# A change to a kernel

A Trainium2 kernel in raw Bass. Each change is traced through the code before it is run; then its result is given, and at the end why.

## The inputs

From the reference program:

~~~python
D_MODEL = 1024
BATCH = 1
SEQ = 2048
DEPTH = 2
DEC_BATCH = 1
DEC_SEQ = 64
PAST_LEN = 1024
CHUNK = 64
Q_BLOCK = 128
EPS = 1e-6
ROPE_BASE = 10000.0
MLA_HEADS = 8
QK_NOPE = 64
QK_ROPE = 32
V_HEAD = 64
Q_LORA = 384
KV_LORA = 256
M_HEADS = 4
M_DK = 64
M_DV = 128
G_HEADS = 8
G_DK = 128
G_DV = 128
CONV_W = 4
MIX_A = MLA_HEADS * V_HEAD + M_HEADS * M_DV
MIX_C = G_HEADS * G_DV
G_CONV_CH = 2 * G_HEADS * G_DK + G_HEADS * G_DV
IN_A_SIZES = (Q_LORA, KV_LORA, QK_ROPE, M_HEADS * M_DK, M_HEADS * M_DK, M_HEADS * M_DV,
              M_HEADS, M_HEADS, M_HEADS * M_DV, MIX_A)
IN_C_SIZES = (G_CONV_CH, G_HEADS, G_HEADS, MIX_C)
IN_A_DIM = sum(IN_A_SIZES)
IN_C_DIM = sum(IN_C_SIZES)
kernel_name = 'hybrid_mla_mlstm_gdn_stream_step'
~~~

## The kernel

This version passes the check below. Parts that the changes do not touch are left out, as marked.

~~~python
from contextlib import ExitStack
import concourse.bass as bass
from concourse import mybir
F32 = mybir.dt.float32
ALU = mybir.AluOpType
ACT = mybir.ActivationFunctionType
AXX = mybir.AxisListType.X
P = 128
D = 1024
SEQ = 2048
DEC = 64
PAST = 1024
KD = D // P
NT = SEQ // P
# ... lines 15 to 21 left out
GH, GD, GC = 8, 128, 3072
# ... lines 23 to 31 left out
class Chain:
    def __init__(self, eng, sem, per_round=0):
        self.eng, self.sem, self.n, self.base, self.k = eng, sem, per_round, 0, 0
    def round(self, t):
        assert self.k in (0, self.n), (self.k, self.n)
        self.base, self.k = t * self.n, 0
    def link(self, ins):
        self.k += 1
        ins.then_inc(self.sem, 1)
        self.eng.wait_ge(self.sem, self.base + self.k)
# ... lines 42 to 53 left out
        self.nc, self.K, self.layer = nc, K, layer
# ... lines 55 to 63 left out
    def load(self, sp, w, b):
        sp.dma_start(self.gate[:, :], b[2 * D:3 * D].partition_broadcast(2)).then_inc(self.bias_in, 16)
        for j in range(3):
            sp.dma_start(self.w[j][:, :, :], w[:, j * D:(j + 1) * D].rearrange("(k p) n -> p k n", p=P)).then_inc(self.w_in[j], 16)
# ... lines 68 to 88 left out
        nc, K, ch, mt = self.nc, self.K, Chain(dve, self.own), self.mt
# ... lines 90 to 104 left out
        ch.link(nc.vector.tensor_tensor(K["scale"][:, self.layer, :, :], mt[:, 8:16, :],
                                        K["cols"][:, g0:g0 + 8].unsqueeze(2).broadcast_to([P, 8, 2]), ALU.mult))
def setup(nc, io, sc, K):
    with ExitStack() as ctx:
        def sb(name, shape):
            return ctx.enter_context(nc.sbuf_tensor(name, shape, F32))
# ... lines 111 to 116 left out
        consts_in, vec_in, bcast_in, cols_done, cols_out, silu_t, silu_done, own, zeroed, zero_set, pad_stored = (
            nc.alloc_semaphore(f"p0_{n}") for n in
            ("consts_in", "vec_in", "bcast_in", "cols_done", "cols_out", "silu_t", "silu_done", "own", "zeroed",
             "zero_set", "pad_stored"))
# ... lines 121 to 185 left out
        for dst, c0 in ((wk, 0), (wv, DN)):
            sp.dma_start(dst[:, k, :].rearrange("p (h d) -> p h d", d=DN),
                         w[k * P:(k + 1) * P, :, c0:c0 + DN]).then_inc(loaded, 16)
def project_a(nc, io, sc, K):
    with ExitStack() as ctx:
        def sb(name, shape):
            return ctx.enter_context(nc.sbuf_tensor("a_" + name, shape, F32))
        def sem(name):
            return nc.alloc_semaphore("a_" + name)
# ... lines 195 to 201 left out
        junk = sb("junk", [P, D])
# ... lines 203 to 210 left out
        qT = sb("qT", [DQ, H, P])
        kT = sb("kT", [DQ, H, P])
# ... lines 213 to 216 left out
        pst = [ctx.enter_context(nc.psum_tensor(f"a_pst{i}", [P, 4, P], F32)) for i in range(2)]
# ... lines 218 to 232 left out
        act_own, dve_own = sem("act_own"), sem("dve_own")
# ... lines 234 to 298 left out
            def claim(name, t):
                b, c = slot(name, t)
                if later(c - 1):
                    pe.wait_ge(freed[b], c - 1)
                return bank[b], filled[b]
# ... lines 304 to 386 left out
            def take(name, t):
                b, c = slot(name, t)
                act.wait_ge(filled[b], c)
                return bank[b], freed[b]
# ... lines 391 to 455 left out
            def take(name, t):
                b, c = slot(name, t)
                dve.wait_ge(filled[b], c)
                return bank[b], freed[b]
# ... lines 460 to 529 left out
def project_past(nc, io, sc, K):
    with ExitStack() as ctx:
        def sb(name, shape):
            return ctx.enter_context(nc.sbuf_tensor("b_" + name, shape, F32))
        def sem(name):
            return nc.alloc_semaphore("b_" + name)
# ... lines 536 to 540 left out
        kT = sb("kT", [DQ, H, PAST])
        v = sb("v", [P, NP, H * DV])
        mod = Modulation(nc, ctx, K, "b_", 1)
        pst, psr, psv, psk = (ctx.enter_context(nc.psum_tensor(f"b_ps{i}", [P, 512], F32)) for i in range(4))
# ... lines 545 to 606 left out
def attend(nc, io, sc, K):
    with ExitStack() as ctx:
        def sb(name, shape):
            return ctx.enter_context(nc.sbuf_tensor("c_" + name, shape, F32))
        def sem(name):
            return nc.alloc_semaphore("c_" + name)
        HALF = 8
        kT = sb("kT", [DQ, H, SEQ + DEC])
# ... lines 615 to 620 left out
        sums = [sb(f"sums{u}", [P, H, 2]) for u in range(2)]
# ... lines 622 to 626 left out
        pst = [ctx.enter_context(nc.psum_tensor(f"c_pst{i}", [P, 4, P], F32)) for i in range(2)]
# ... lines 628 to 634 left out
        scored, expd, part_max, row_max, masked = (
            sem(n) for n in ("scored", "expd", "part_max", "row_max", "masked"))
# ... lines 637 to 644 left out
        tiles = {t: -(-keys[t] // P) for t in order}
# ... lines 646 to 728 left out
            def scores(s):
                t, h = head(s)
                n, k = rows(t), at(t)
                if t == TS:
                    pe.wait_ge(s_keys_in[h], 32)
                elif h == 0 and t % 4 == 0:
                    pe.wait_ge(keys_in[t // 4], 16)
                if h == 0:
                    pe.wait_ge(q_in[k % 2], 16 * (k // 2 + 1))
                for i in range(pieces[t]):
                    if before_at[s, i]:
                        pe.wait_ge(expd, before_at[s, i])
                    c0, c1 = i * HALF * P, min((i + 1) * HALF * P, keys[t])
                    for a in range(c0, c1, 512):
                        b = min(a + 512, c1)
                        o = place[s, i] * HALF * P + a - c0
                        mm = nc.tensor.matmul(ps[:n, o:o + b - a], q[k % 2][:, h, :n],
                                              kT[:, h, col0[t] + a:col0[t] + b], start=True, stop=True)
                    mm.then_inc(scored, 1)
# ... lines 748 to 888 left out
def mlstm(nc, io, sc, K):
    with ExitStack() as ctx:
        def sb(name, shape):
            return ctx.enter_context(nc.sbuf_tensor("m_" + name, shape, F32))
        def sem(name):
            return nc.alloc_semaphore("m_" + name)
        w_out = sb("w_out", [P, KD, D])
        gate = sb("gate", [P, 2, D])
        qk = [sb(f"qk{u}", [P, 512]) for u in range(2)]
# ... lines 898 to 913 left out
        sq = sb("sq", [P, MH, P])
        ex = [sb(f"ex{u}", [P, 16]) for u in range(2)]
        qT = sb("qT", [MK, MH, P])
        kT = sb("kT", [MK, MH, P])
# ... lines 918 to 937 left out
        ident, upto, after, negm, ones = (K["consts"][:, j, :] for j in (0, 1, 2, 4, 6))
# ... lines 939 to 949 left out
        def claim(pe, name, t):
            b, c = at(name, t)
            if later(c - 1):
                pe.wait_ge(freed[b], c - 1)
            return bank[b], filled[b]
        def take(eng, name, t):
            b, c = at(name, t)
            eng.wait_ge(filled[b], c)
            return bank[b], freed[b]
        def used(eng, name, t):
            b, c = at(name, t)
            eng.wait_ge(freed[b], c)
# ... lines 962 to 1139 left out
        def _(act):
# ... lines 1141 to 1144 left out
            def split_heads(dst, o, n, free, scale=1.0):
                nc.scalar.activation(dst[:, 0:MH:2, :n], by_head(o[0:MK, 0:2 * P], n), ACT.Copy, scale=scale)
                nc.scalar.activation(dst[:, 1:MH:2, :n], by_head(o[MK:P, 0:2 * P], n), ACT.Copy,
                                     scale=scale).then_inc(free, 1)
# ... lines 1149 to 1159 left out
            def body(t, u, i, nxt):
# ... lines 1161 to 1166 left out
                for h in range(MH):
                    ins = nc.scalar.activation(e[:n, h, :n], e[:n, h, :n], ACT.Exp, bias=g[u][:n, h:h + 1])
# ... lines 1169 to 1176 left out
        def _(dve):
# ... lines 1178 to 1209 left out
            def residual(t, u, half):
# ... lines 1211 to 1218 left out
                ins = nc.vector.tensor_tensor(xo[:n, c], xo[:n, c], x[u][:n, c], ALU.add)
# ... lines 1220 to 1289 left out
def project_c(nc, io, sc, K):
    with ExitStack() as ctx:
        def sb(name, shape):
            return ctx.enter_context(nc.sbuf_tensor("d_" + name, shape, F32))
        def sem(name):
            return nc.alloc_semaphore("d_" + name)
        NB = GC // P
        W = 4 * P
# ... lines 1298 to 1301 left out
        hT = [sb(f"hT{u}", [P, KD, W]) for u in range(2)]
        past = [sb(f"past{s}", [P, 3, NB]) for s in range(2)]
        prow = sb("prow", [3 * NB, P])
        xb = [sb(f"xb{u}", [P, 3 + W]) for u in range(2)]
# ... lines 1306 to 1312 stand in the diff
        pst = [ctx.enter_context(nc.psum_tensor(f"d_pst{i}", [P, 4, P], F32)) for i in range(2)]
        bank = [ctx.enter_context(nc.psum_tensor(f"d_bank{i}", [P, 512], F32)) for i in range(3)]
        tok = [ctx.enter_context(nc.psum_tensor(f"d_tok{i}", [P, 4, P], F32)) for i in range(2)]
        psc = ctx.enter_context(nc.psum_tensor("d_psc", [P, 512], F32))
        filled = [sem(f"filled{b}") for b in range(3)]
        freed = [sem(f"freed{b}") for b in range(3)]
        turned = [sem(f"turned{b}") for b in range(2)]
        turned_out = [sem(f"turned_out{b}") for b in range(2)]
# ... lines 1321 to 1326 stand in the diff
        tailT, tail_out, tail_stored = sem("tailT"), sem("tail_out"), sem("tail_stored")
        x_in = sem("x_in")
# ... lines 1329 to 1331 left out
        ident, ones = (K["consts"][:, CONST_NAMES.index(n), :] for n in ("ident", "ones"))
        parts = [(c, c + 4 * P) for c in range(0, GC, 4 * P)] + [(GC, W_C)]
        w_sem = [sem(f"w_in{j}") for j in range(len(parts))]
        ROUNDS = [[TS]] + [list(range(r, r + 4)) for r in range(0, NT, 4)]
# ... lines 1336 to 1342 left out
        work, late = [Item("norm", 0), Item("x", 0)], []
        def put_block(r, b):
            turn = Item("turn", r, b)
# ... lines 1346 to 1377 left out
        turns = [w for w in work if w.kind == "turn"]
        xs_items = [w for w in work if w.kind == "x"]
        norms = [w for w in work if w.kind == "norm"]
        zs = [w for w in work if w.kind == "z"]
        banked = [w for w in work if w.kind in ("block", "z", "ab")]
        for group in (blocks, turns, xs_items, norms, zs):
            for k, w in enumerate(group):
                w.k = k
        for k, w in enumerate(banked):
            w.bank, w.held = k % 3, k // 3 + 1
# ... lines 1388 to 1400 stand in the diff
        block = ctx.enter_context(nc.Block())
        @block.sync
        def _(sp):
            sp.dma_start(prow[:, :], io["state_gdn_conv"].rearrange("j (b p) -> (j b) p", p=P)).then_inc(past_in, 16)
            for j, (c0, c1) in enumerate(parts):
                if j >= 2:
                    sp.wait_ge(w_sem[j - 2], 16)
                sp.dma_start(w_in[:, :, c0:c1], io["c_w_in"][:, c0:c1].rearrange("(k p) n -> p k n", p=P)).then_inc(w_sem[j], 16)
# ... lines 1409 to 1419 left out
                    dst = sc["g_qT" if w.a < GH else "g_kT"][t0:t0 + w.tiles, :, w.a % GH, 0:w.n]
# ... lines 1421 to 1432 left out
        def _(pool):
# ... lines 1434 to 1440 left out
            for w in work:
# ... lines 1442 to 1448 left out
                elif w.kind == "block":
# ... lines 1450 to 1455 left out
                    nc.gpsimd.tensor_copy(xb[u][:, 0:3], ends).then_inc(headed, 1)
                    pool.wait_ge(freed[w.bank], w.held)
# ... lines 1458 to 1468 stand in the diff
            pe.wait_ge(past_in, 16)
            nc.tensor.transpose(psc[:, 0:3 * NB], prow[:, :], ident[0:3 * NB, 0:3 * NB]).then_inc(pastT, 1)
            for w in work:
                n = w.n
                if w.kind in ("block", "z", "ab"):
                    if w.r == 0:
                        pe.wait_ge(w_sem[w.a // 4 if w.kind == "block" else -1], 16)
# ... lines 1476 to 1493 left out
                elif w.kind in ("z", "ab"):
                    c0, width = (GC + 16 + w.b * 512, 512) if w.kind == "z" else (GC, 16)
                    for k in range(KD):
                        mm = nc.tensor.matmul(o[:n, 0:width], hT[w.r % 2][:, k, w.a * P:w.a * P + n],
                                              w_in[:, k, c0:c0 + width], start=(k == 0), stop=(k == KD - 1))
                    mm.then_inc(filled[w.bank], 1)
                elif w.kind == "turn":
                    if w.a >= GH:
                        u = w.v % 2
                        pe.wait_ge(silu_done, w.k + 1)
                        if w.v >= 2:
                            pe.wait_ge(turned_out[u], w.v // 2)
# ... lines 1506 to 1512 stand in the diff
                        else:
                            pe.wait_ge(past_set, 1)
                        if tails:
# ... lines 1516 to 1526 stand in the diff
                    if w.r > 0:
                        pe.wait_ge(tail_out, 1)
                    nc.tensor.transpose(psc[0:3 * NB, 0:P], past[SAMPLE if w.r == 0 else PROMPT][:, :, :].rearrange("p j b -> p (j b)"),
# ... lines 1530 to 1535 stand in the diff
                if w.kind == "norm":
# ... lines 1537 to 1539 left out
                    nc.scalar.activation(xn[:n, :], x[:n, :], ACT.Square, scale=float(D) ** -0.5,
                                         accum_out=xs[:n, 0:1]).then_inc(x_squared, 1)
                    act.wait_ge(x_squared, w.k + 1)
                elif w.kind == "x":
                    s = SAMPLE if w.r == 0 else PROMPT
                    for k in range(KD):
                        if k % 4 == 0:
                            act.wait_ge(xT_done, 2 * w.k + 1 + k // 4)
                        ins = nc.scalar.activation(hT[w.r % 2][:, k, w.a * P:w.a * P + n], pst[k // 4][:, k % 4, :n],
                                                   ACT.Identity, bias=K["shift"][:, 1, k, s:s + 1],
                                                   scale=K["scale"][:, 1, k, s:s + 1])
                        if k % 4 == 3:
                            ins.then_inc(hT_done, 1)
                elif w.kind == "block":
# ... lines 1554 to 1558 left out
                    nc.scalar.activation(xb[u][:, 3:3 + w.w], bank[w.bank][:, 0:w.w], ACT.Copy).then_inc(freed[w.bank], 1)
                    act.wait_ge(convolved, w.k + 1)
                    if w.k >= 1:
                        act.wait_ge(silu_done, w.k)
                    nc.scalar.activation(th[:, 0:w.w], cv[:, 0:w.w], ACT.Tanh).then_inc(tanhed, 1)
                elif w.kind == "z":
# ... lines 1565 to 1568 left out
                    nc.scalar.activation(tz[:n, :], bank[w.bank][:n, :], ACT.Tanh, scale=0.5).then_inc(z_tanh, 1)
# ... lines 1570 to 1575 stand in the diff
                elif w.kind == "tails":
# ... lines 1577 to 1580 left out
                    nc.scalar.activation(prow[:, :], psc[0:3 * NB, 0:P], ACT.Copy).then_inc(tail_out, 1)
# ... lines 1582 to 1586 left out
        def _(dve):
# ... lines 1588 to 1592 left out
            for w in work:
# ... lines 1594 to 1601 left out
                elif w.kind == "block":
# ... lines 1603 to 1609 left out
                    for j in range(1, CW):
                        ins = nc.vector.scalar_tensor_tensor(cv[:, 0:w.w], xb[u][:, j:j + w.w], tap[j],
                                                             cv[:, 0:w.w], ALU.mult, ALU.add)
                        if j < CW - 1:
                            ch.link(ins)
                    ins.then_inc(convolved, 1)
                    dve.wait_ge(tanhed, w.k + 1)
                    if w.k >= 2:
# ... lines 1618 to 1629 stand in the diff
                                          psc[:n, c0:c0 + 8 * m].rearrange("p (j e) -> p j e", e=8)[:, :, 0]).then_inc(sums_out, 1)
                elif w.kind == "z":
# ... lines 1632 to 1636 left out
                elif w.kind == "ab":
# ... lines 1638 to 1640 left out
def local(nc, io, sc, K):
    with ExitStack() as ctx:
        def sb(name, shape):
            return ctx.enter_context(nc.sbuf_tensor("l_" + name, shape, F32))
        def sem(name):
            return nc.alloc_semaphore("l_" + name)
        GR = range(2)
        LAG = 9
        NB = 4
# ... lines 1650 to 1664 stand in the diff
        prod = sb("prod", [P, 2048])
# ... lines 1666 to 1670 left out
        u16 = sb("u16", [P, NT + 1, 2 * GH])
# ... lines 1672 to 1692 stand in the diff
            a = i + LAG
            work += [("X32", i), ("E", a), ("TT32", i), ("KK0", a), ("X64", i), ("KK1", a), ("TT64", i), ("qk", a)]
# ... lines 1695 to 1701 stand in the diff
        def claim(pe, name, i):
            k = use[name, i]
            if k >= 8:
                pe.wait_ge(freed[k % 8], k // 8)
            return bank[k % 8], filled[k % 8]
        def done(eng, name, i):
            k = use[name, i]
            eng.wait_ge(filled[k % 8], k // 8 + 1)
        def take(eng, name, i):
            done(eng, name, i)
            return bank[use[name, i] % 8], freed[use[name, i] % 8]
        def used(eng, name, i):
            k = use[name, i]
            eng.wait_ge(freed[k % 8], k // 8 + 1)
        def heads(c):
            return slice(4 * c, 4 * c + 4)
        def view(o, m=P):
            return o[:, :].rearrange("p (h m) -> p h m", m=m)
# ... lines 1720 to 1722 left out
        block = ctx.enter_context(nc.Block())
# ... lines 1724 to 1741 stand in the diff
                b, j = IN_BATCH[i]
                if j == 0 and b >= 2:
                    sp.wait_ge(T_ready, b - 1)
                sp.wait_ge(st_D[i % 2], 64 * (i // 2 + 1))
                sp.dma_start(B[b % 2][j * 32:(j + 1) * 32, 0:SQ * SQ], sc["g_D"][TL[i]]).then_inc(B_in[b % 2], 16)
            def store_batch(b):
                n, m0 = 32 * len(BATCH[b]), 32 * BATCH[b][0]
                sp.wait_ge(T_ready, b + 1)
                sp.dma_start(sc["g_T"][m0:m0 + n, :], T[b % 2][:n, 0:SQ * SQ]).then_inc(st_T, 16)
                sp.wait_ge(TT_ready, b + 1)
                sp.dma_start(sc["g_TTd"][m0:m0 + n, :], TT[:n, :]).then_inc(st_TT, 16)
# ... lines 1753 to 1774 left out
            def next_levels(i):
# ... lines 1776 to 1779 left out
                        load_levels(x)
# ... lines 1781 to 1788 stand in the diff
                if a == 5:
# ... lines 1790 to 1796 stand in the diff
                    gather(a - 1)
                next_levels(i)
# ... lines 1799 to 1806 stand in the diff
                sp.wait_ge(st_D[u], 64 * n)
            for v in range(RING):
                sp.wait_ge(st_out[v], 32 * len(range(v, TILES, RING)))
        @block.tensor
        def _(pe):
            def products(name, i, left, right):
                o, fill = claim(pe, name, i)
                c = int(name[-1])
# ... lines 1815 to 1829 stand in the diff
                pe.wait_ge(lv_in[v], LV * (i // RING + 1))
                used(pe, "KK1", i)
# ... lines 1832 to 1835 left out
                mm.then_inc(fill, 1)
            def level32_out(i):
                v, x = i % RING, Xe[i % 2]
                o, fill = claim(pe, "TT32", i)
# ... lines 1840 to 1845 left out
                o, fill = claim(pe, "T10", i)
# ... lines 1847 to 1850 left out
            def level64(i):
                v = i % RING
                o, fill = claim(pe, "X64", i)
# ... lines 1854 to 1857 left out
                mm.then_inc(fill, 1)
            def level64_out(i):
                v = i % RING
                o, fill = claim(pe, "TT64", i)
                used(pe, "X64", i)
                used(pe, "TT32", i)
                for h in range(GH):
                    mm = nc.tensor.matmul(o[0:64, h * 64:(h + 1) * 64], X64[i % 2][64:128, h, :], TTo[v][64:128, h, 64:128],
                                          start=True, stop=True)
# ... lines 1867 to 1884 stand in the diff
                    level32_out(i)
                elif name == "X64":
# ... lines 1887 to 1890 left out
        def _(act):
            nc.scalar.activation(ea[:, :], K["a_log"], ACT.Exp).then_inc(par_a, 1)
            act.wait_ge(par_d, 1)
            nc.scalar.activation(soft[:, :, :], soft[:, :, :], ACT.Exp, scale=-1.0).then_inc(par_a, 1)
            act.wait_ge(par_a, 2)
            nc.scalar.activation(soft[:, :, :], soft[:, :, :], ACT.Ln, bias=1.0).then_inc(par_a, 1)
            nc.scalar.activation(lr[:, :, :], lr[:, :, :], ACT.Ln).then_inc(par_a, 1)
# ... lines 1898 to 1915 stand in the diff
                    done(act, "T10", i - 2)
                for r, q in PAIRS:
                    ins = nc.scalar.activation(Xe[i % 2][quarter(q), :, :], o[quarter(q), 0:GH * SQ].rearrange(
                        "p (h m) -> p h m", m=SQ), ACT.Copy)
                ins.then_inc(free, 1)
            def level32_out(i):
                o, free = take(act, "T10", i)
                nc.scalar.activation(Tc[i % RING][quarter(1), :, 0:SQ], o[quarter(1), 0:GH * SQ].rearrange(
                    "p (h m) -> p h m", m=SQ), ACT.Copy).then_inc(free, 1)
            def level64(i):
# ... lines 1926 to 1928 left out
                nc.scalar.activation(X64[i % 2][64:128, :, :], view(o, 64)[64:128], ACT.Copy).then_inc(free, 1)
# ... lines 1930 to 1941 stand in the diff
                if b >= 1:
                    act.wait_ge(st_TT, 16 * b)
                nc.scalar.activation(TT[:n, :].rearrange("p (s i) -> p s i", i=SQ),
                                     T[b % 2][:n, 0:SQ * SQ].rearrange("p (i s) -> p s i", s=SQ), ACT.Copy).then_inc(TT_ready, 1)
            for name, i in work:
                if name == "E":
# ... lines 1948 to 1955 stand in the diff
                    level32(i)
                elif name == "TT32":
                    level32_out(i)
                elif name == "X64":
                    level64(i)
                elif name == "TT64":
                    level64_out(i)
                    if i == 12:
# ... lines 1964 to 2005 stand in the diff
            NTH = [P, NT + 1, GH]
            ch.link(nc.vector.tensor_tensor(u16[:, :, 0:GH], K["abb"][:, :, 0:GH], K["dt_b"].unsqueeze(1).broadcast_to(NTH), ALU.add))
            ch.link(nc.vector.tensor_scalar(u16[:, :, GH:], K["abb"][:, :, GH:], -1.0, None, ALU.mult))
            ch.link(nc.vector.tensor_scalar(lr[:, :, :], K["ss"][:, :, GH:], EPS, None, ALU.add))
            nc.vector.scalar_tensor_tensor(soft[:, :, :], u16[:, :, :], -1.0, u16[:, :, :], ALU.mult, ALU.max).then_inc(par_d, 1)
            ch.link(nc.vector.tensor_scalar(K["eq"][:, :, :], K["ss"][:, :, 0:GH], EPS, EPS * GD, ALU.add, ALU.mult))
            dve.wait_ge(par_a, 4)
            ch.link(nc.vector.scalar_tensor_tensor(soft[:, :, :], u16[:, :, :], 0.0, soft[:, :, :], ALU.max, ALU.add))
            nc.vector.scalar_tensor_tensor(lb[:, :, :], soft[:, :, GH:], -1.0, lr[:, :, :], ALU.mult, ALU.subtract).then_inc(par_d, 1)
            ch.link(nc.vector.tensor_tensor(gg[:, :, :], soft[:, :, 0:GH], ea[:, :].unsqueeze(1).broadcast_to(NTH), ALU.mult))
# ... lines 2016 to 2034 stand in the diff
                for i in range(1, 8):
                    w = prod[:n, 0:4 * i * i].rearrange("p (q c j) -> p q c j", c=i, j=i)
                    inv.link(nc.vector.tensor_tensor(
                        w, Tq[:, :, 0:i, 0:i].rearrange("p q j c -> p q c j"),
                        Bq[:, :, 0:i, i].unsqueeze(2).broadcast_to([n, 4, i, i]), ALU.mult))
                    inv.link(nc.vector.tensor_reduce(Tq[:, :, i, 0:i], w, AXX, ALU.add))
            def at_block(a, n, r0, c0, rows_, cols_):
                return a[:n, 0:SQ * SQ].rearrange("p (s i) -> p s i", i=SQ)[:, r0:r0 + rows_, c0:c0 + cols_]
            def contract(n, out, left, right, i, c, j, last=None):
# ... lines 2044 to 2047 left out
                ins = nc.vector.tensor_reduce(out, w, AXX, ALU.add)
# ... lines 2049 to 2058 left out
            def blocks32(b, n, step):
# ... lines 2060 to 2064 left out
                else:
                    contract(n, at_block(T[b % 2], n, 16, 0, 8, 16), at_block(T[b % 2], n, 16, 16, 8, 8), x[:, 0:8, :], 8, 16, 8)
                    contract(n, at_block(T[b % 2], n, 24, 0, 8, 16), at_block(T[b % 2], n, 24, 16, 8, 16), x, 8, 16, 16, T_ready)
            def invert(b, step):
                n = 32 * len(BATCH[b])
                if step == 0:
                    dve.wait_ge(B_in[b % 2], 16 * sum(len(BATCH[x]) for x in range(b % 2, b + 1, 2)))
                    if b >= 2:
                        dve.wait_ge(st_T, 16 * (b - 1))
                        dve.wait_ge(TT_ready, b - 1)
                    blocks8(b, n)
                elif step == 1:
# ... lines 2077 to 2079 left out
            def level32_out(i):
                o, free = take(dve, "TT32", i)
                for r, q in PAIRS:
                    ins = nc.vector.tensor_copy(TTo[i % RING][quarter(r), :, quarter(q)],
                                                o[quarter(r), 0:GH * SQ].rearrange("p (h m) -> p h m", m=SQ))
                ins.then_inc(free, 1)
            def solve(a):
                b, step = (a - 1) // 4, (a - 1) % 4
                if 0 <= b < len(BATCH):
                    invert(b, step)
# ... lines 2090 to 2097 stand in the diff
                solve(a)
            for i in range(13, TILES):
                level32_out(i)
def recur(nc, io, sc, K):
    with ExitStack() as ctx:
        def sb(name, shape):
            return ctx.enter_context(nc.sbuf_tensor("r_" + name, shape, F32))
        def sem(name):
            return nc.alloc_semaphore("r_" + name)
        GR = range(2)
        TILES = NT + 1
# ... lines 2109 to 2111 left out
        kT, qT, TT, aT, z, ke, vb = ([sb(f"{n}{u}", [P, GH, P]) for u in range(2)]
# ... lines 2113 to 2115 left out
        S = [sb(f"S{s}", [P, GH, P]) for s in range(2)]
# ... lines 2117 to 2126 left out
        kT_in, qT_in, TT_in, aT_in, kv_in, z_in, x_in = (
            [sem(f"{n}_in{u}") for u in range(2)] for n in ("kT", "qT", "TT", "aT", "kv", "z", "x"))
# ... lines 2129 to 2134 left out
        sx, nk = K["sx"], K["nk"]
# ... lines 2136 to 2148 left out
        def claim(pe, name, t):
            b = BANK[name]
            if count[name, t] > 1:
                pe.wait_ge(freed[b], count[name, t] - 1)
            return bank[b], filled[b]
        def take(eng, name, t):
            done(eng, name, t)
            return bank[BANK[name]], freed[BANK[name]]
        def done(eng, name, t):
            eng.wait_ge(filled[BANK[name]], count[name, t])
        def used(eng, name, t):
            eng.wait_ge(freed[BANK[name]], count[name, t])
        def heads(c):
            return slice(4 * c, 4 * c + 4)
        def view(o):
            return o[:, :].rearrange("p (h m) -> p h m", m=P)
# ... lines 2165 to 2177 left out
        def _(sp):
# ... lines 2179 to 2239 left out
        def _(pe):
            def products(name, t, c, left, right):
                o, filled_ = claim(pe, f"{name}{c}", t)
                for h in range(4 * c, 4 * c + 4):
                    mm = nc.tensor.matmul(o[:, (h - 4 * c) * P:(h - 4 * c + 1) * P], left(h), right(h), start=True, stop=True)
                mm.then_inc(filled_, 1)
# ... lines 2246 to 2293 left out
        def _(act):
# ... lines 2295 to 2297 left out
            def square_x(t):
# ... lines 2299 to 2302 left out
                nc.scalar.activation(yo[:n, :], x[t % 2][:n, :], ACT.Square, scale=float(D) ** -0.5,
                                     accum_out=fs[:n, 0:1]).then_inc(x2_squared, 1)
            for t in range(TILES):
# ... lines 2306 to 2317 left out
                for h in range(GH):
                    sq = nc.scalar.activation(mix[:, h, :], o_sb[:, h, :], ACT.Square, accum_out=ms[:, h:h + 1])
# ... lines 2320 to 2455 left out
        sc = {"ym": scratch("ym", (T, S_W)), "v": scratch("v", (T, H * DV)), "kT": scratch("kT", (DQ, H, T)),
              "qT": scratch("qT", (DQ, H, T)), "pv": scratch("pv", (PAST, H * DV)),
              "pkT": scratch("pkT", (DQ, H, PAST)), "x1": scratch("x1", (T, D)),
              "mix": scratch("mix", (T, D)), "qkv": scratch("qkv", (SEQ + P, GC)), "z": scratch("z", (T, D)), "gate": scratch("gate", (2, 2, D)),
              "g_T": scratch("g_T", ((NT + 1) * 32, 1024)), "g_TTd": scratch("g_TTd", ((NT + 1) * 32, 1024))}
# ... lines 2461 to 2463 left out
        K = {}
# ... lines 2465 to 2512 left out
    for name, shape in OUTPUTS:
# ... lines 2514 to 2517 left out
~~~

## The check

Each version is built for the chip and then run in the instruction-level simulator with its race detector on. The run must end, and the outputs must be finite and agree with the reference within bounds. A version can fail by a data race, a semaphore race, a deadlock, NaN or inf, wrong values, a read of memory that it has not written, or a refusal by the build. The simulator fills memory that was never written with NaN and refuses most reads of bytes that still belong to an earlier tile.

## Change 1, to the kernel above

~~~diff
--- before.py
+++ after.py
@@ -1306,7 +1306,8 @@
         cv = sb("cv", [P, W])
         th = sb("th", [P, W])
         sl = [sb(f"sl{u}", [P, W]) for u in range(2)]
-        sq = sb("sq", [P, W])
+        sq = [sb(f"sq{u}", [P, W]) for u in range(2)]
+        junk = sb("junk", [P, P])
         ts = [sb(f"ts{u}", [P, 4, P]) for u in range(2)]
         tz = sb("tz", [P, 512])
         zo = sb("zo", [P, 512])
@@ -1321,6 +1322,7 @@
         (past_in, pastT, past_set, past_zero, wconv_half, x_squared, x_mean, x_rstd, x_scaled, xT_done, hT_done) = (
             sem(n) for n in ("past_in", "pastT", "past_set", "past_zero", "wconv_half", "x_squared", "x_mean", "x_rstd",
                              "x_scaled", "xT_done", "hT_done"))
+        act_own = sem("act_own")
         (headed, tailed, convolved, tanhed, silu_done, squared, summed, sums_out, z_tanh, own) = (
             sem(n) for n in ("headed", "tailed", "convolved", "tanhed", "silu_done", "squared", "summed", "sums_out",
                              "z_tanh", "own"))
@@ -1388,13 +1390,12 @@
         for w in blocks:
             w.turn = next(x for x in turns if x.block is w)
         wide = [w for w in turns if w.a < 2 * GH]
+        queries = [w for w in turns if w.a < GH]
         tokens = [w for w in turns if w.a >= GH]
-        for group, name in ((wide, "q"), (tokens, "v")):
-            for k, w in enumerate(group):
-                if name == "q":
-                    w.q = k
-                else:
-                    w.v = k
+        for k, w in enumerate(queries):
+            w.q = k
+        for k, w in enumerate(tokens):
+            w.v = k
         for w in wide:
             w.stored = sum(1 for y in wide if y.k % 2 == w.k % 2 and y.k <= w.k)
         rounds_x = {r: sum(len(ROUNDS[y]) for y in range(r + 1)) for r in range(len(ROUNDS))}
@@ -1458,11 +1459,6 @@
                     pool.wait_ge(headed, w.k + 1)
                     nc.gpsimd.tensor_copy(ends, xb[u][:, w.w:w.w + 3]).then_inc(tailed, 1)
                     pool.wait_ge(tailed, w.k + 1)
-                elif w.kind == "turn" and w.a < 2 * GH:
-                    pool.wait_ge(silu_done, w.k + 1)
-                    if w.q >= 1:
-                        pool.wait_ge(summed, w.q)
-                    nc.gpsimd.tensor_tensor(sq[:, 0:w.w], sl[w.k % 2][:, 0:w.w], sl[w.k % 2][:, 0:w.w], ALU.mult).then_inc(squared, 1)
         @block.tensor
         def _(pe):
             tails = 0
@@ -1506,7 +1502,7 @@
                         for j in range(w.tiles):
                             mm = nc.tensor.transpose(tok[u][:n, j, :], sl[w.k % 2][:, j * n:(j + 1) * n], ident)
                         mm.then_inc(turned[u], 1)
-                    if w.a < 2 * GH:
+                    if w.a < GH:
                         pe.wait_ge(squared, w.q + 1)
                         if w.q >= 1:
                             pe.wait_ge(sums_out, w.q)
@@ -1516,11 +1512,11 @@
                             pe.wait_ge(tail_out, tails)
                         c0 = 256 + w.q % 2 * 32
                         for j in range(w.tiles):
-                            mm = nc.tensor.matmul(psc[:n, c0 + 8 * j:c0 + 8 * j + 8], sq[:, j * n:(j + 1) * n], ones[:, 0:8],
+                            mm = nc.tensor.matmul(psc[:n, c0 + 8 * j:c0 + 8 * j + 8], sq[w.q % 2][:, j * n:(j + 1) * n], ones[:, 0:8],
                                                   start=True, stop=True)
                         mm.then_inc(summed, 1)
                 elif w.kind == "tails":
-                    summed_up = sum(1 for y in wide if work.index(y) < work.index(w))
+                    summed_up = sum(1 for y in queries if work.index(y) < work.index(w))
                     tails += 1
                     pe.wait_ge(sums_out, summed_up)
                     pe.wait_ge(tailed, 1 + max(b.k for b in blocks if (b.r == 0) == (w.r == 0)))
@@ -1530,6 +1526,7 @@
                                         ident).then_inc(tailT, 1)
         @block.scalar
         def _(act):
+            ch = Chain(act, act_own)
             tails = 0
             for w in work:
                 n = w.n
@@ -1570,6 +1567,10 @@
                 elif w.kind == "turn" and w.a >= GH:
                     u = w.v % 2
                     act.wait_ge(turned[u], w.v // 2 + 1)
+                    if w.a < 2 * GH:
+                        for j in range(w.tiles):
+                            t = ROUNDS[w.r][j]
+                            ch.link(nc.scalar.activation(junk[:n, :], tok[u][:n, j, :], ACT.Square, accum_out=K["ss"][:n, t, w.a:w.a + 1]))
                     if w.v >= 2:
                         act.wait_ge(st_t[u], 16 * (w.v // 2))
                     nc.scalar.activation(ts[u][:n, 0:w.tiles, :], tok[u][:n, 0:w.tiles, :], ACT.Copy).then_inc(turned_out[u], 1)
@@ -1618,12 +1619,19 @@
                         last = turns[w.k - 2]
                         if last.a >= GH:
                             dve.wait_ge(turned[last.v % 2], last.v // 2 + 1)
+                        if last.a < GH:
+                            dve.wait_ge(squared, last.q + 1)
                         if last.a < 2 * GH:
-                            dve.wait_ge(squared, last.q + 1)
                             dve.wait_ge(st_s[u], 16 * last.stored)
                     nc.vector.scalar_tensor_tensor(sl[u][:, 0:w.w], th[:, 0:w.w], 1.0, cv[:, 0:w.w],
                                                    ALU.add, ALU.mult).then_inc(silu_done, 1)
-                elif w.kind == "turn" and w.a < 2 * GH:
+                    if w.a < GH:
+                        q = w.turn.q
+                        dve.wait_ge(silu_done, w.k + 1)
+                        if q >= 2:
+                            dve.wait_ge(summed, q - 1)
+                        nc.vector.tensor_tensor(sq[q % 2][:, 0:w.w], sl[u][:, 0:w.w], sl[u][:, 0:w.w], ALU.mult).then_inc(squared, 1)
+                elif w.kind == "turn" and w.a < GH:
                     t0, m, c0 = ROUNDS[w.r][0], w.tiles, 256 + w.q % 2 * 32
                     dve.wait_ge(summed, w.q + 1)
                     nc.vector.tensor_copy(K["ss"][:n, t0:t0 + m, w.a],
@@ -1650,15 +1658,15 @@
         TILES = NT + 1
         RING = 4
         DEEP = LAG + 2
+        LOADS = 3
         TL = [TS] + list(range(NT))
         BATCH = [[0]] + [list(range(b, b + 4)) for b in range(1, TILES, 4)]
         IN_BATCH = {i: (b, j) for b, batch in enumerate(BATCH) for j, i in enumerate(batch)}
         SQ = 32
         FLAT = SQ * SQ + SQ
-        kT, qT, gm, M, aT = ([sb(f"{n}{u}", [P, GH, P]) for u in range(2)] for n in ("kT", "qT", "gm", "M", "aT"))
+        kT, qT = ([sb(f"{n}{v}", [P, GH, P]) for v in range(LOADS)] for n in ("kT", "qT"))
+        M, aT = ([sb(f"{n}{u}", [P, GH, P]) for u in range(2)] for n in ("M", "aT"))
         nA = [sb(f"nA{v}", [P, GH, P]) for v in range(DEEP)]
-        mu = sb("mu", [P, GH, P])
-        qs = sb("qs", [P, GH, P])
         B = [sb(f"B{u}", [P, FLAT]) for u in range(2)]
         T = [sb(f"T{u}", [P, FLAT]) for u in range(2)]
         TT = sb("TT", [P, SQ * SQ])
@@ -1672,21 +1680,22 @@
         soft = sb("soft", [P, NT + 1, 2 * GH])
         lr = sb("lr", [P, NT + 1, GH])
         lb = sb("lb", [P, NT + 1, GH])
+        Gc = sb("Gc", [P, NT + 1, GH])
         ea = sb("ea", [P, GH])
         bank = [ctx.enter_context(nc.psum_tensor(f"l_bank{i}", [P, 512], F32)) for i in range(8)]
         filled = [sem(f"filled{b}") for b in range(8)]
         freed = [sem(f"freed{b}") for b in range(8)]
         par_d, par_a, own, inv_own, cleared = (sem(n) for n in ("par_d", "par_a", "own", "inv_own", "cleared"))
-        kT_in, qT_in, st_aT, st_D, B_in = ([sem(f"{n}{u}") for u in range(2)] for n in ("kT_in", "qT_in", "st_aT", "st_D", "B_in"))
-        gm_ready, mu_ready, aT_ready, T_ready, TT_ready, st_T, st_TT = (
-            sem(n) for n in ("gm_ready", "mu_ready", "aT_ready", "T_ready", "TT_ready", "st_T", "st_TT"))
+        kT_in, qT_in = ([sem(f"{n}_in{v}") for v in range(LOADS)] for n in ("kT", "qT"))
+        st_aT, st_D, B_in = ([sem(f"{n}{u}") for u in range(2)] for n in ("st_aT", "st_D", "B_in"))
+        decayed, masked, T_ready, TT_ready, st_T, st_TT = (sem(n) for n in ("decayed", "masked", "T_ready", "TT_ready", "st_T", "st_TT"))
         lv_in = [sem(f"lv_in{v}") for v in range(RING)]
         st_out = [sem(f"st_out{v}") for v in range(RING)]
         LV = 16 * 7
         const = {name: K["consts"][:, j, :] for j, name in enumerate(CONST_NAMES)}
         ident = const["ident"]
         gg, sx = K["gg"], K["sx"]
-        work = []
+        work = [("sums", 0)]
         for a in range(LAG):
             work += [("E", a), ("KK0", a), ("KK1", a), ("qk", a)]
         for i in range(TILES - LAG):
@@ -1695,7 +1704,7 @@
         tail = list(range(TILES - LAG, TILES))
         for g in (tail[0:1], tail[1:3], tail[3:5], tail[5:7], tail[7:9]):
             work += [(n, i) for n in ("X32", "TT32", "X64", "TT64") for i in g]
-        BANKS = {"E": ("E0", "E1", "small"), "KK0": ("KK0",), "KK1": ("KK1",),
+        BANKS = {"sums": ("sums",), "E": ("E0", "E1"), "KK0": ("KK0",), "KK1": ("KK1",),
                  "qk": ("qk0", "qk1"), "X32": ("X32",), "TT32": ("TT32", "T10"), "X64": ("X64",), "TT64": ("TT64",)}
         order = [(name, i) for w, i in work for name in BANKS[w]]
         use = {key: k for k, key in enumerate(order)}
@@ -1724,18 +1733,18 @@
         @block.sync
         def _(sp):
             def load(i):
-                u, t = i % 2, TL[i]
-                if i >= 2:
-                    done(sp, "qk1", i - 2)
-                sp.dma_start(kT[u][:, :, :], sc["g_kT"][t]).then_inc(kT_in[u], 16)
-                sp.dma_start(qT[u][:, :, :], sc["g_qT"][t]).then_inc(qT_in[u], 16)
+                v, t = i % LOADS, TL[i]
+                if i >= LOADS:
+                    done(sp, "qk1", i - LOADS)
+                sp.dma_start(kT[v][:, :, :], sc["g_kT"][t]).then_inc(kT_in[v], 16)
+                sp.dma_start(qT[v][:, :, :], sc["g_qT"][t]).then_inc(qT_in[v], 16)
             def store_products(i):
                 u, t = i % 2, TL[i]
                 used(sp, "KK1", i)
                 for r in range(NB):
                     sp.dma_start(sc["g_D"][t][r * GH:(r + 1) * GH, :].rearrange("h (s i) -> s h i", i=SQ),
                                  nA[i % DEEP][quarter(r), :, quarter(r)]).then_inc(st_D[u], 16)
-                sp.wait_ge(aT_ready, 2 * i + 2)
+                used(sp, "qk1", i)
                 sp.dma_start(sc["g_aT"][t][0:64], aT[u][0:64, :, :]).then_inc(st_aT[u], 16)
                 sp.dma_start(sc["g_aT"][t][64:128, :, 64:128], aT[u][64:128, :, 64:128]).then_inc(st_aT[u], 16)
             def gather(i):
@@ -1781,8 +1790,8 @@
                 elif j == 0:
                     for x in BATCH[b][2:4]:
                         load_levels(x)
-            load(0)
-            load(1)
+            for i in range(LOADS):
+                load(i)
             for a in range(LAG):
                 if a >= 1:
                     gather(a - 1)
@@ -1790,7 +1799,7 @@
                     store_batch(0)
                     load_levels(0)
                 store_products(a)
-                load(a + 2)
+                load(a + LOADS)
             for i in range(TILES):
                 a = i + LAG
                 if a - 1 < TILES:
@@ -1799,8 +1808,8 @@
                 store_levels(i)
                 if a < TILES:
                     store_products(a)
-                if a + 2 < TILES:
-                    load(a + 2)
+                if a + LOADS < TILES:
+                    load(a + LOADS)
             for u in range(2):
                 n = (TILES + 1 - u) // 2
                 sp.wait_ge(st_aT[u], 32 * n)
@@ -1815,15 +1824,20 @@
                 for h in range(4):
                     mm = nc.tensor.matmul(o[:, h * P:(h + 1) * P], left[:, 4 * c + h, :], right[:, 4 * c + h, :], start=True, stop=True)
                 mm.then_inc(fill, 1)
+            def sums():
+                o, fill = claim(pe, "sums", 0)
+                n = (NT + 1) * GH
+                for j, name in enumerate(("upto", "after", "ones")):
+                    mm = nc.tensor.matmul(o[:, j * n:(j + 1) * n], const[name], gg[:, :, :].rearrange("p t h -> p (t h)"),
+                                          start=True, stop=True)
+                mm.then_inc(fill, 1)
             def decays(i):
                 for c in GR:
                     o, fill = claim(pe, f"E{c}", i)
-                    pe.wait_ge(gm_ready, 2 * i + c + 1)
-                    nc.tensor.matmul(view(o), const["after"], gm[i % 2][:, heads(c), :], start=True, stop=True).then_inc(fill, 1)
-                o, fill = claim(pe, "small", i)
-                for j, name in enumerate(("upto", "after", "ones")):
-                    mm = nc.tensor.matmul(o[:, j * GH:(j + 1) * GH], const[name], gg[:, TL[i], :], start=True, stop=True)
-                mm.then_inc(fill, 1)
+                    for h in range(4):
+                        g = gg[:, TL[i], 4 * c + h:4 * c + h + 1]
+                        mm = nc.tensor.matmul(o[:, h * P:(h + 1) * P], g.broadcast_to([P, P]), const["upto"], start=True, stop=True)
+                    mm.then_inc(fill, 1)
             def level32(i):
                 v = i % RING
                 o, fill = claim(pe, "X32", i)
@@ -1867,18 +1881,20 @@
                 mm.then_inc(fill, 1)
             pe.wait_ge(par_d, 3)
             for name, i in work:
-                u = i % 2
-                if name == "E":
+                v = i % LOADS
+                if name == "sums":
+                    sums()
+                elif name == "E":
                     decays(i)
                 elif name == "KK0":
-                    pe.wait_ge(kT_in[u], 16 * (i // 2 + 1))
-                    products("KK0", i, kT[u], kT[u])
+                    pe.wait_ge(kT_in[v], 16 * (i // LOADS + 1))
+                    products("KK0", i, kT[v], kT[v])
                 elif name == "KK1":
-                    products("KK1", i, kT[u], kT[u])
+                    products("KK1", i, kT[v], kT[v])
                 elif name == "qk":
-                    pe.wait_ge(qT_in[u], 16 * (i // 2 + 1))
-                    products("qk0", i, kT[u], qT[u])
-                    products("qk1", i, kT[u], qT[u])
+                    pe.wait_ge(qT_in[v], 16 * (i // LOADS + 1))
+                    products("qk0", i, kT[v], qT[v])
+                    products("qk1", i, kT[v], qT[v])
                 elif name == "X32":
                     level32(i)
                 elif name == "TT32":
@@ -1898,18 +1914,27 @@
             act.wait_ge(par_d, 2)
             nc.scalar.activation(K["nk"][:, :, :], lr[:, :, :], ACT.Exp, scale=0.5).then_inc(par_a, 1)
             nc.scalar.activation(K["bk"][:, :, :], lb[:, :, :], ACT.Exp).then_inc(par_a, 1)
+            act.wait_ge(par_d, 4)
+            n = (NT + 1) * GH
+            o, free = take(act, "sums", 0)
+            nc.scalar.activation(sx[:, :, :, :].rearrange("p t j h -> p j t h"),
+                                 o[:, 0:3 * n].rearrange("p (j t h) -> p j t h", j=3, h=GH), ACT.Exp).then_inc(free, 1)
             def decays(i):
                 for c in GR:
                     o, free = take(act, f"E{c}", i)
                     if i >= 2:
                         used(act, f"KK{c}", i - 2)
-                        act.wait_ge(mu_ready, 2 * (i - 2) + c + 1)
+                        used(act, f"qk{c}", i - 2)
                     for h in range(4):
-                        ins = nc.scalar.activation(M[i % 2][:, 4 * c + h, :], o[:, h * P:(h + 1) * P], ACT.Exp,
-                                                   bias=lb[:, TL[i], 4 * c + h:4 * c + h + 1])
+                        ins = nc.scalar.activation(M[i % 2][:, 4 * c + h, :], o[:, h * P:(h + 1) * P], ACT.Relu, scale=-1.0,
+                                                   bias=Gc[:, TL[i], 4 * c + h:4 * c + h + 1])
                     ins.then_inc(free, 1)
-                o, free = take(act, "small", i)
-                nc.scalar.activation(sx[:, TL[i], :, :], o[:, 0:3 * GH].rearrange("p (j h) -> p j h", h=GH), ACT.Exp).then_inc(free, 1)
+                for c in GR:
+                    used(act, f"E{c}", i)
+                    for h in range(4 * c, 4 * c + 4):
+                        ins = nc.scalar.activation(M[i % 2][:, h, :], M[i % 2][:, h, :], ACT.Exp, scale=-1.0,
+                                                   bias=lb[:, TL[i], h:h + 1])
+                    ins.then_inc(decayed, 1)
             def level32(i):
                 o, free = take(act, "X32", i)
                 if i >= 2:
@@ -1930,12 +1955,6 @@
             def level64_out(i):
                 o, free = take(act, "TT64", i)
                 nc.scalar.activation(TTo[i % RING][0:64, :, 64:128], view(o, 64)[0:64], ACT.Copy).then_inc(free, 1)
-            def scores(i):
-                for c in GR:
-                    o, free = take(act, f"qk{c}", i)
-                    if i >= 1:
-                        act.wait_ge(aT_ready, 2 * (i - 1) + c + 1)
-                    nc.scalar.activation(qs[:, heads(c), :], view(o), ACT.Copy).then_inc(free, 1)
             def turned_batch(b):
                 n = 32 * len(BATCH[b])
                 act.wait_ge(T_ready, b + 1)
@@ -1948,8 +1967,6 @@
                     decays(i)
                     if i == 5:
                         turned_batch(0)
-                elif name == "qk":
-                    scores(i)
                 elif name == "X32":
                     if i in (0, 4, 8):
                         turned_batch(i // 4 + 1)
@@ -1964,42 +1981,16 @@
                         turned_batch(4)
         @block.gpsimd
         def _(pool):
-            def over_rows(a, m=P):
-                return a.unsqueeze(2).broadcast_to([a.shape[0], a.shape[1], m])
-            def over_heads(name, m=4):
-                return const[name].unsqueeze(1).broadcast_to([P, m, P])
-            def sources(i):
-                for c in GR:
-                    if i >= 2:
-                        done(pool, f"E{c}", i - 2)
-                    nc.gpsimd.tensor_tensor(gm[i % 2][:, heads(c), :], over_rows(gg[:, TL[i], heads(c)]), over_heads("upto"),
-                                            ALU.mult).then_inc(gm_ready, 1)
             def masks(i):
                 for c in GR:
-                    used(pool, f"E{c}", i)
-                    if i >= 1:
-                        pool.wait_ge(aT_ready, 2 * (i - 1) + c + 1)
-                    nc.gpsimd.tensor_tensor(mu[:, heads(c), :], M[i % 2][:, heads(c), :], over_heads("upto"),
-                                            ALU.mult).then_inc(mu_ready, 1)
-            def scores(i):
-                u = i % 2
-                for c in GR:
-                    used(pool, f"qk{c}", i)
-                    pool.wait_ge(mu_ready, 2 * i + c + 1)
-                    if c == 0 and i >= 2:
-                        pool.wait_ge(st_aT[u], 32 * (i // 2))
-                    nc.gpsimd.tensor_tensor(aT[u][:, heads(c), :], qs[:, heads(c), :], mu[:, heads(c), :],
-                                            ALU.mult).then_inc(aT_ready, 1)
+                    pool.wait_ge(decayed, 2 * i + c + 1)
+                    m = M[i % 2][:, heads(c), :]
+                    nc.gpsimd.affine_select(m, m, [[0, 4], [1, P]], ALU.is_ge, 0.0, base=0, channel_multiplier=-1).then_inc(masked, 1)
             for v in range(RING):
                 nc.gpsimd.memset(TTo[v][:, :, :], 0.0).then_inc(cleared, 1)
                 nc.gpsimd.memset(Tc[v][:, :, :], 0.0).then_inc(cleared, 1)
-            pool.wait_ge(par_d, 3)
-            sources(0)
             for a in range(TILES):
-                if a + 1 < TILES:
-                    sources(a + 1)
                 masks(a)
-                scores(a)
         @block.vector
         def _(dve):
             ch = Chain(dve, own)
@@ -2016,19 +2007,28 @@
             ch.link(nc.vector.tensor_scalar(gg[:, :, :], gg[:, :, :], -1.0, None, ALU.mult))
             nc.vector.memset(gg[DEC:P, TS, :], 0.0).then_inc(par_d, 1)
             dve.wait_ge(par_d, 3)
+            o, _ = take(dve, "sums", 0)
+            nc.vector.tensor_copy(Gc[:, :, :], o[:, 0:(NT + 1) * GH].rearrange("p (t h) -> p t h", h=GH)).then_inc(par_d, 1)
             for u in range(2):
                 ch.link(nc.vector.memset(T[u][:, :], 0.0))
                 ch.link(nc.vector.memset(T[u][:, 0:SQ * SQ + SQ].rearrange("p (s i) -> p s i", i=SQ + 1)[:, :, 0:1], 1.0))
             inv = Chain(dve, inv_own)
-            def decayed(i):
+            def key_scores(i):
                 for c in GR:
                     o, free = take(dve, f"KK{c}", i)
-                    used(dve, f"E{c}", i)
+                    dve.wait_ge(masked, 2 * i + c + 1)
                     if c == 0 and i >= DEEP:
                         done(dve, "X64", i - DEEP)
                         dve.wait_ge(st_D[(i - DEEP) % 2], 64 * ((i - DEEP) // 2 + 1))
                     nc.vector.scalar_tensor_tensor(nA[i % DEEP][:, heads(c), :], view(o), -1.0, M[i % 2][:, heads(c), :],
                                                    ALU.mult, ALU.mult).then_inc(free, 1)
+            def attended(i):
+                u = i % 2
+                for c in GR:
+                    o, free = take(dve, f"qk{c}", i)
+                    if c == 0 and i >= 2:
+                        dve.wait_ge(st_aT[u], 32 * (i // 2))
+                    nc.vector.tensor_tensor(aT[u][:, heads(c), :], view(o), M[u][:, heads(c), :], ALU.mult).then_inc(free, 1)
             def blocks8(b, n):
                 Bq = B[b % 2][:n, :].rearrange("p (q r) -> p q r", r=264)[:, :, 0:256].rearrange("p q (j c) -> p q j c", c=SQ)
                 Tq = T[b % 2][:n, :].rearrange("p (q r) -> p q r", r=264)[:, :, 0:256].rearrange("p q (j c) -> p q j c", c=SQ)
@@ -2090,8 +2090,9 @@
             for a in range(TILES):
                 if a >= LAG:
                     level32_out(a - LAG)
+                key_scores(a)
+                attended(a)
                 solve(a)
-                decayed(a)
             for a, levels in ((17, (8, 9, 10)), (18, (11, 12)), (19, ()), (20, ())):
                 for i in levels:
                     level32_out(i)
~~~

### Trace

1. Inventory, in diff order.
 - `project_c`: `sq` becomes two buffers, with new `junk` [P,P] and semaphore `act_own`.
 - `w.q` now numbers only queries (a<8). The Pool square is removed. PE sums only queries. The `tails` count uses `queries`.
 - ACT squares keys out of `tok[u]` with `accum_out` into `K["ss"]`. DVE squares queries inside the block item.
 - `local`: kT/qT go to three slots. `gm`, `mu`, `qs` and their semaphores go. `Gc`, `decayed`, `masked` and a `sums` bank use arrive, and `small` goes.
 - Decays are rebuilt as G_m − G_t. Pool runs `affine_select` on M. DVE makes `aT` straight from PSUM, and `solve(a)` moves behind the products.

2. `sq` on DVE. Block q=0 writes sq0 and q=1 writes sq1. q=2 waits `summed` ≥ 1, the PE read of sq0. q=7 waits 6, the read by turn 5, same parity. `dve.wait_ge(silu_done, w.k + 1)` precedes the read of `sl[u]`, and PE waits `squared` ≥ q+1. Overwriting `sl[u]` at block k waits `squared, last.q + 1` for queries, `turned` for keys, and the store for both. Every reader is covered.

3. Can that new wait lock up? Block q needs `summed` ≥ q−1, so PE turn q−2, which waits `sums_out` ≥ q−2, so DVE turn q−3 must precede block q in `work`. The old code needed turn k−4 before block k through the Pool `squared` chain. The ordering lines (1346 on) are left out. With two `sl` buffers, a turn three blocks late would be odd, but no printed line proves the lag.

4. Key sums. `tok[u][:n, j, :]` has tokens on partitions and 128 channels free, so Square plus `accum_out` gives the per-token sum that the ones-matmul gave. Round 0: n=64, t=16, one tile. Round 1: t=0..3. ACT waits `turned[u]` ≥ v//2+1. PE refills `tok[u]` only after `turned_out[u]`, incremented by the Copy behind the squares. `junk` rewrites are separated by `ch.link`, whose count runs on with per_round 0. ACT writes ss columns 8..15 and DVE 0..7, so they are disjoint. An initial fill of `ss`, if any, is in left-out lines.

5. `psc`. Only queries touch the sum columns now. DVE increments `sums_out` once per query turn, and `summed_up` counts queries, so the tails wait is reachable and covers every DVE read. Key turns no longer need the `tail_out` wait since they leave that bank.

6. Space. `project_c` grows 2048+512 = 2560 bytes per partition. w_in is about 8·4112·4 = 131584 and hT 32768, so the phase is heavy, but widths of several K and x tensors are left out and the total cannot be formed. `local` loses 16 KiB and gains 8 KiB + 544. Semaphores grow by one here and by one in `local` (−3, +2, +2). The Trainium skill (Architecture, The Big Picture) gives 256 per core; the total is not printed.

7. `sums` bank. Columns are 3·17·8 = 408 ≤ 512. Each matmul has start=True on its own columns and nothing accumulates, so clearing the bank's bits does no harm. PE waits par_d 3. DVE reads, then raises par_d to 4. ACT waits par_d 4 before its own read. Two engines reading one bank together would be the collision the Trainium skill's PSUM page describes; `act.wait_ge(par_d, 4)` separates them. ACT frees once, so E1 of tile 1 (use 8, bank 0) can claim. The views (j t h) and `p j t h` of `sx` agree.

8. Decay algebra. The stationary operand is g_s broadcast over columns and the moving one is `upto`, so row m, column t holds G_t. Relu(−G_t + Gc_m) is the negated sum over m<s≤t when t>m, because gg ≤ 0, and 0 for t≤m. Exp(−that + lb) equals the old M. Subtracting prefix sums costs some rounding, bounded by 128 terms in fp32. Does the second pass read unfinished bytes? `used(act, f"E{c}", i)` waits on the first pass's increment.

9. Mask. The expression is t − p ≥ 0 with pattern [[0,4],[1,128]] and multiplier −1: keep t≥m, else 0, which is `upto`. Pool works on SBUF only. nA was unmasked before. `blocks8` reads `Bq[:, :, 0:i, i]`, strictly above the diagonal, so zeros below are harmless there. aT was masked by `upto` already.

10. M lifetime. Tile i: ACT gives `decayed` 2i+c+1, Pool gives `masked` 2i+c+1, DVE waits that in `key_scores`, and `attended` follows it. ACT refills slot i%2 after KK{c} and qk{c} of i−2 are freed, both by DVE after reading M. i=2 needs tile 0, i=16 needs tile 14.

11. aT and its store. DVE waits st_aT[u] ≥ 32·(i//2): i=2 gives 32, i=16 gives 256, eight earlier even tiles. SP now waits only qk1's free instead of a count of two. Is half 0 covered? The Trainium skill's PSUM page calls the VectorE queue strict FIFO, and its VectorE page says the next operation does not start until the pipe empties. The increment rides on half 1's completion, behind half 0.

12. Loads. Slots are 0,1,2; load(3) waits qk1 of tile 0 filled, the last PE reader. PE waits 16·(i//3+1): i=3 gives 32, i=16 (slot 1) gives 96, and slot 1 has tiles 1,4,7,10,13,16, six loads. Prologue loads reach 11, the main loop 12..16. No tile is missed.

13. Banks and DVE order. In steady state there are 11 uses per step: X32, E0, E1, TT32, T10, KK0, X64, KK1, TT64, qk0, qk1. X64(i) reuses qk0(a−1)'s bank and KK1(a) reuses qk1(a−1)'s; `attended(a-1)` frees both without needing step a. With `solve(a)` now last, X32 at i=0 needs T_ready 2 on ACT, from solve(8); qk(8) is earlier in `work`. i=4 needs solve(12) and follows qk(12). i=8 is in the tail, behind qk(16), and needs solve(16). Step-0 solves need gather(a−1), which SP issues first in stage a. The left-out `next_levels` body is the remaining piece; batch b finishes at a=4b+4, while in batches 1 and 2 its first tile is used at a=4b+6.

14. Removed Pool waits. par_d 3, E, qk and aT waits went with `gm`, `mu`, `qs`. Pool reads only M, behind `decayed`. The PE loop no longer uses `u` in any printed branch.

15. Weighing. No printed line gives a fault. The riskiest new access is the in-place M passing ACT, ACT, Pool, DVE, closed by `used(act, f"E{c}", i)`, `decayed`, `masked` and the KK/qk frees. Residual risks are the unseen turn lag (deadlock), the unseen space total and rounding in G_m − G_t. A pass is forecast.

Verdict before the run: it passes the check (chance of passing: 77 in 100).

### Result

The version failed with a data race.

~~~text
RaceCondition: Single-core race (core 0)
WRITE(l_prod) without proper synchronization with prior op READ(l_prod) which is DVE instruction #2570, but this WRITE is only synchronized with DVE instructions through #2569.
Prior Instruction I-20955 : DVE TensorReduce wait:S[l_inv_own]>=29 out=[dt.float32@l_T0_set+768:[[1056, 32], [32, 8], [1, 16]]] in=[dt.float32@l_prod_set:[[2048, 32], [16, 128], [1, 16]]] op=AluOpType.add axis=AxisListType.X  update:S[l_T_ready]++1
Current Instruction I-20968 : DVE TensorTensor wait:S[l_B_in1]>=64 out=[dt.float32@l_prod_set:[[2048, 128], [1, 4]]] in=[dt.float32@l_T1_set:[[1056, 128], [264, 4]], dt.float32@l_B1_set+1:[[1056, 128], [264, 4]]] op=AluOpType.mult  update:S[l_inv_own]++1
~~~

## Trying a fix

The message sets a write of `l_prod` by a TensorTensor, waiting `l_B_in1` >= 64, against the read in DVE instruction #2570, the TensorReduce that raises `T_ready`; the writer is ordered only through #2569. The reduce closes batch 0 in `solve(4)`; the writer opens batch 1 in `solve(5)`. That last `contract` passes `T_ready`, and no DVE wait follows on it. Before the change `decayed(4)` ran behind `solve(4)`: its KK1 free let SP store tile 4's products, `gather(4)` followed, and `B_in1` reaching 64 covered the reduce. Moving `solve(a)` behind `key_scores` and `attended` puts the KK1 free ahead of the reduce and cuts that cover for every batch boundary. The repair can supply a wait on the previous batch's `T_ready` at step 0. Placed there, it keeps the new order and costs one wait per batch.

~~~diff
--- before.py
+++ after.py
@@ -2070,4 +2070,6 @@
                 if step == 0:
                     dve.wait_ge(B_in[b % 2], 16 * sum(len(BATCH[x]) for x in range(b % 2, b + 1, 2)))
+                    if b >= 1:
+                        dve.wait_ge(T_ready, b)
                     if b >= 2:
                         dve.wait_ge(st_T, 16 * (b - 1))
~~~

Batches 0 to b-1 raise `T_ready` once each, so the count b is reached exactly by the last reduce of the previous batch, earlier in DVE's own order; the wait cannot lock up. It orders `prod` reuse at batches 1 to 4 and also one `T_ready` increment behind the last. No space or semaphore is added. The remaining risk is a later fault that the stop hid, in the left-out `next_levels` or in the rounding of the decays. Chance of passing: 82 in 100.

The patched version passed the check.

The run confirms that the patched wait closes the report at batch 1; the patched version was not run on a chip. The patch cures the fault and keeps the change. Losing the cover through `B_in` does not leave every batch boundary bare. At `solve(9)` and `solve(13)`, `key_scores` waits `masked`, which leads back through ACT's `decays` to `turned_batch` and its wait for `T_ready` 2 and 3. At `solve(17)`, `level32_out(9)` waits for PE's TT32 of tile 9, which follows PE's wait for the X64 free of tile 8, and ACT gives that free behind its wait for `T_ready` 4. The patched wait adds nothing at these three; only batch 1 needs it.

## Why change 1 failed

Two DVE instructions that use the same scratch, at least one of them writing it, need a wait chain that starts at or behind the first and ends ahead of the second, or an explicit drain between them. The message shows one case of that rule for a same-engine reuse, a write behind a read. Before the change the round trip through SP supplied the chain, although no line was written for `prod`. Batch 1 is the boundary left bare: `turned_batch(0)` runs on ACT only behind `decays(5)`, so `masked` for tile 5 carries no news of `T_ready`.

On a chip (not run), harm is unlikely. Four DVE products lie between read and write, the queue is strict FIFO, and the Trainium skill's VectorE page reports that one intervening operation removed the staleness it measured, which was read-after-write.

The trace in hindsight. Step 13 went wrong. It noted "With `solve(a)` now last" and tested that move only for banks and deadlock: who waits for `T_ready`, and when. No step asked who orders the reuse of `prod`, though `prod = sb("prod", [P, 2048])` has a single buffer. The printed code shows it: for b=1, step 0 of `invert` waits only `B_in`.

Step 11 used the VectorE page loosely. The gap it cites is described there as start-to-start and not a visibility fence. No report touched that store, and the patched version keeps it. Step 14 listed the removed Pool waits but not this ordering, which vanished without any wait for it being deleted. Step 15's "No printed line gives a fault" does not hold: the single `prod`, the moved `solve(a)` and the waits of step 0 are all printed.

To carry over. When a block is moved across another on the same engine, take each scratch buffer reused between successive calls and retrace the wait that ordered that reuse. A round trip through another engine covers only instructions issued up to the increment it starts from.
